# A change to a kernel

A Trainium2 kernel in Tile. Each change is traced through the code before it is run; then its result is given, and at the end why.

## The inputs

From the reference program:

~~~python
D_MODEL = 1024
BATCH = 1
SEQ = 512
DEPTH = 1
GRID_W = 64
CTX_LEN = 256
N_ADA = 6
DIFF_HEADS = 8
DIFF_DH = 64
Q_W = 2 * DIFF_HEADS * DIFF_DH
K_W = 2 * DIFF_HEADS * DIFF_DH
V_W = DIFF_HEADS * 2 * DIFF_DH
ATTN_OUT = V_W
Q_BLK = 128
ROPE_BASE = 10000.0
SGU_CHUNK = 128
SGU_GROUPS = 8
SGU_W = 1024
SGU_GROUP_W = SGU_W // SGU_GROUPS
Z_W = 2 * SGU_W
GATE_W = 2 * D_MODEL
IN_W = Q_W + K_W + V_W + Z_W + GATE_W
PEER_HEADS = 8
PEER_N_KEYS = 128
PEER_N_EXPERTS = PEER_N_KEYS * PEER_N_KEYS
PEER_TOPK = 16
PEER_PK_DIM = 128
PEER_Q_DIM = 2 * PEER_PK_DIM
PEER_BLK = 128
RMS_EPS = 1e-6
kernel_name = 'hybrid_diffattn_sgu_peer_dit_layer'
_drawn_inputs = setup_inputs
def setup_inputs(seed: int = 0) -> dict:
    key = jax.random.key(seed)
    ks = jax.random.split(key, 28)
    D = D_MODEL
    def nrm(k, shape, scale):
        return jax.random.normal(k, shape, jnp.float32) * scale
    return {
        'x': nrm(ks[0], (BATCH, SEQ, D), 1.0),
        'c': nrm(ks[1], (BATCH, D), 1.0),
        'ctx': nrm(ks[2], (BATCH, CTX_LEN, D), 1.0),
        'c_ctx': nrm(ks[3], (D,), 1.0),
        'w_ada': nrm(ks[4], (DEPTH, D, N_ADA * D), 0.2 * D ** -0.5),
        'b_ada': nrm(ks[5], (DEPTH, N_ADA * D), 0.02),
        'g_pre_mix': 1.0 + nrm(ks[6], (DEPTH, D), 0.02),
        'g_post_mix': 1.0 + nrm(ks[7], (DEPTH, D), 0.02),
        'g_pre_ffn': 1.0 + nrm(ks[8], (DEPTH, D), 0.02),
        'g_post_ffn': 1.0 + nrm(ks[9], (DEPTH, D), 0.02),
        'w_in': nrm(ks[10], (DEPTH, D, IN_W), D ** -0.5),
        'b_gate': nrm(ks[11], (DEPTH, GATE_W), 0.02),
        'lambda_q1': nrm(ks[12], (DEPTH, DIFF_DH), 0.1),
        'lambda_k1': nrm(ks[13], (DEPTH, DIFF_DH), 0.1),
        'lambda_q2': nrm(ks[14], (DEPTH, DIFF_DH), 0.1),
        'lambda_k2': nrm(ks[15], (DEPTH, DIFF_DH), 0.1),
        'subln_g': 1.0 + nrm(ks[16], (DEPTH, 2 * DIFF_DH), 0.02),
        'sgu_ln_g': 1.0 + nrm(ks[17], (DEPTH, SGU_W), 0.02),
        'sgu_ln_b': nrm(ks[18], (DEPTH, SGU_W), 0.02),
        'sgu_w': nrm(ks[19], (DEPTH, SGU_GROUPS, SGU_CHUNK, SGU_CHUNK), SGU_CHUNK ** -0.5),
        'sgu_b': 1.0 + nrm(ks[20], (DEPTH, SGU_GROUPS, SGU_CHUNK), 0.02),
        'w_branch_attn': nrm(ks[21], (DEPTH, ATTN_OUT, D), ATTN_OUT ** -0.5),
        'w_branch_sgu': nrm(ks[22], (DEPTH, SGU_W, D), SGU_W ** -0.5),
        'w_out': nrm(ks[23], (DEPTH, D, D), D ** -0.5),
        'peer_w_query': nrm(ks[24], (DEPTH, D, PEER_HEADS * PEER_Q_DIM), D ** -0.5),
        'peer_sub_keys': nrm(ks[25], (DEPTH, 2, PEER_N_KEYS, PEER_PK_DIM), PEER_PK_DIM ** -0.5),
        'peer_u': nrm(ks[26], (DEPTH, PEER_N_EXPERTS, D), D ** -0.5),
        'peer_v': nrm(ks[27], (DEPTH, PEER_N_EXPERTS, D), D ** -0.5),
    }
def setup_inputs(seed=0):
    import zlib
    import numpy as np
    out = dict(_drawn_inputs(seed))
    spreads = {}
    factors = {'g_pre_mix': 6.108,
     'g_post_mix': 7.556,
     'g_pre_ffn': 2.878,
     'g_post_ffn': 8.0,
     'b_gate': 8.0,
     'lambda_q1': 4.827,
     'lambda_k1': 2.951,
     'lambda_q2': 8.0,
     'lambda_k2': 4.675,
     'subln_g': 8.0,
     'sgu_ln_g': 8.0,
     'sgu_ln_b': 8.0,
     'sgu_b': 8.0}
    for name, (base, spread) in spreads.items():
        noise = np.random.default_rng([zlib.crc32(name.encode()), seed]).standard_normal(out[name].shape)
        drawn = base * np.exp(spread * noise) if base else spread * noise
        out[name] = __import__('jax').numpy.asarray(drawn.astype(out[name].dtype))
    for name, factor in factors.items():
        out[name] = (out[name] * factor).astype(out[name].dtype)
    return out
~~~

## The kernel

This version passes the check below. Parts that the changes do not touch are left out, as marked.

~~~python
import math
from collections import deque
from contextlib import ExitStack
import numpy as np
import concourse.bacc as bacc
import concourse.bass as bass
import concourse.tile as tile
from concourse import mybir
from concourse.bass_utils import run_bass_kernel_spmd
from concourse.masks import make_identity
F32 = mybir.dt.float32
F32R = mybir.dt.float32r
BF16 = mybir.dt.bfloat16
I32 = mybir.dt.int32
U32 = mybir.dt.uint32
AF = mybir.ActivationFunctionType
ALU = mybir.AluOpType
AX = mybir.AxisListType
PSUM = bass.MemoryType.PSUM
DRAM = bass.MemoryType.DRAM
P = 128
D = 1024
T = 512
NX = 256
NC_ = 8
NT = 4
GRID_W = 64
TOPK = 16
NH = 8
EPS = 1e-6
LAM_INIT = 0.8 - 0.6 * math.exp(0.0)
NEG = -3.0e38
C_GPM, C_GPOM, C_GPF, C_GPOF, C_ADA, C_GATE, C_SUB = 0, 8, 16, 24, 32, 80, 96
N_COLS = 97
R_C, R_CC, R_LNG, R_LNB, R_SB, R_LAM = 0, 1024, 2048, 3072, 4096, 5120
N_ROWS = 5376
IDX_V, IDX_K, IDX_Q, IDX_ZU, IDX_ZV = 0, 8, 16, 24, 32
IDX_GS, IDX_BS, IDX_GA, IDX_BA, IDX_OUT, IDX_QRY = 40, 48, 56, 64, 72, 80
N_W = 96
NA = 1
NB = NT - NA
TB = NB * P
AHEAD = 3
GCH = 8
NBLK = 128
SPILL = 74
def body(ctx, nc, tc, a, out):
    cp = ctx.enter_context(tc.tile_pool(name="cp", bufs=1))
    sm = ctx.enter_context(tc.tile_pool(name="sm", bufs=4))
    dp = ctx.enter_context(tc.tile_pool(name="dp", bufs=1, space=DRAM))
    wp = ctx.enter_context(tc.tile_pool(name="wp", bufs=3))
    fs = ctx.enter_context(ExitStack())
    fp = fs.enter_context(tc.tile_pool(name="fp", bufs=1))
    hs = ExitStack()
    hp_ = hs.enter_context(tc.tile_pool(name="hp", bufs=1))
    ident = cp.tile([P, P], F32, name="ident")
    make_identity(nc, ident)
    ones = cp.tile([P, P], F32, name="ones")
    nc.vector.memset(ones, 1.0)
    mhalf = cp.tile([P, 1], F32, name="mhalf")
    nc.vector.memset(mhalf, -0.5)
    cols = cp.tile([P, N_COLS], F32, name="cols")
    nc.sync.dma_start(cols, a["cols"])
    xnew_d = dp.tile([NT, P, D], F32, name="xnew_d")
    gS_d = dp.tile([SPILL, P, TB], F32, name="gS_d")
    G_d = dp.tile([NBLK // GCH, P, TB, GCH], F32, name="G_d")
    def rsqrt(o, x, scale, eps):
        n = o.shape[-1]
        nc.vector.tensor_scalar(o, x, scale, eps, op0=ALU.mult, op1=ALU.add)
        nc.gpsimd.tensor_tensor(o, o, mhalf.to_broadcast([P, n]), op=ALU.pow)
    def bcast_row(dst, off, n):
        nc.sync.dma_start(dst, a["rows"][:, off:off + n].to_broadcast([P, n]))
    U_START, U_QRY = (2, 0), ((1, 3), (1, 3))
    n_ahead = SPILL + AHEAD
    LAST = (4, 5, 6, 7, 0, 1, 2, 3)
    def plan():
        for kind in ("w", "w2"):
# ... lines 78 to 106 left out
        for k, kind in enumerate(("q", "w")):
# ... lines 108 to 124 left out
    dest, ready, raws = {}, {}, {}
    RAWS, SPLITS = 4, 3
    state = {"load": 0, "split": 0}
    def w_load(i):
        kind, n = order[i]
        src = {"w": lambda: a["w"][n], "w2": lambda: a["w"][n], "q": lambda: a["w"][n], "a": lambda: a["wada"][n], "u": lambda: a["uT"][n],
               "v": lambda: a["uv"][n * P:(n + 1) * P, D:]}[kind]()
        r = wp.tile([P, D], F32, name="w_raw", tag="w_raw", bufs=RAWS)
        nc.sync.dma_start(r, src)
        raws[i] = r
    def w_split(i):
        r = raws.pop(i)
        if order[i][0] == "a":
            ready[i] = r
            return
        if order[i] in dest:
            hi, lo = dest[order[i]]
        else:
            hi = wp.tile([P, D], F32R, name="w_hi", tag="w_hi", bufs=3)
            lo = wp.tile([P, D], F32R, name="w_lo", tag="w_lo", bufs=3)
        nc.scalar.activation(hi, r, AF.Copy)
        eng = nc.gpsimd if order[i] in on_pool else nc.vector
        eng.tensor_tensor(lo, r, hi.bitcast(F32), op=ALU.subtract)
        ready[i] = (hi, lo)
    def w_ahead(loads, splits):
        while state["load"] < min(loads, len(order)):
            w_load(state["load"])
            state["load"] += 1
        while state["split"] < min(splits, len(order)):
            w_split(state["split"])
            state["split"] += 1
    def w_get(kind, n):
        i = place[kind, n]
        w_ahead(i + RAWS, i + SPLITS)
        return ready.pop(i)
    def mm3(ps, lh, ll, rh, rl, first, last):
        nc.tensor.matmul(ps, lh, rh, start=first, stop=False)
        nc.tensor.matmul(ps, lh, rl, start=False, stop=False)
        nc.tensor.matmul(ps, ll, rh, start=False, stop=last)
    hT = [hp_.tile([P, NC_, T], F32R, name=f"hT{k}") for k in range(2)]
    vnat = fp.tile([P, 6, D], F32, name="vnat", tag="big_a")
    zu_d = dp.tile([8, P, T], F32, name="zu_d")
    gs_d = dp.tile([5, P, T], F32, name="gs_d")
    ga_d = dp.tile([4, P, T], F32, name="ga_d")
    rc_d = dp.tile([1, NX], F32, name="rc_d")
    rows_d = dp.tile([4, D], F32, name="rows_d")
    mod = cp.tile([P, 2, 48], F32, name="mod")
    sil = [fp.tile([P, D], F32, name="sil0")]
    att = ExitStack()
    ap_ = att.enter_context(tc.tile_pool(name="attn1", bufs=1))
    hcT = [ap_.tile([P, NC_, NX], F32R, name=f"hcT{k}") for k in range(2)]
    ET = mybir.EngineType
    by_hand = {ET.Pool, ET.DVE, ET.Activation, ET.PE}
    with tc.manual_schedule(engines=by_hand), tc.tile_pool(name="st0", bufs=1) as s0, tc.tile_pool(name="st0w", bufs=4) as s0w:
        xT = s0.tile([P, NC_, T], F32, name="xT")
        cT = s0.tile([P, NC_, NX], F32, name="cT")
        for c in range(0, NC_, 2):
            nc.sync.dma_start(xT[:, c:c + 2], a["xT"][:, c:c + 2])
        sil.append(s0.tile([P, D], F32, name="sil1"))
        bcast_row(sil[0], R_C, D)
        sca = s0.tile([P, 2, 8], F32, name="sca")
        rb = [s0.tile([P, n], F32, name=f"rb{n}") for n in (T, NX)]
        ws, cn = {}, []
        def ada_load(c):
            for i in (8 + c, c):
                ws[i] = s0w.tile([P, D], F32, name="ada_w", bufs=8)
                nc.sync.dma_start(ws[i], a["wada"][i])
# ... lines 192 to 194 left out
        with tc.tile_pool(name="ps0", bufs=1, space=PSUM) as ps0:
            ssq = s0.tile([P, T], F32, name="ssq")
            for c in range(NC_):
# ... lines 198 to 200 left out
                sq = s0w.tile([P, T], F32, name="sq", bufs=2)
                nc.scalar.activation(sq, xT[:, c], AF.Square)
                nc.vector.tensor_tensor(ssq, ssq, sq, op=ALU.add)
            pss = ps0.tile([P, NT], F32, name="pss")
# ... lines 205 to 207 left out
            rx = s0.tile([P, NT], F32, name="rx")
            nc.vector.tensor_scalar(rx, pss, 1.0 / D, EPS, op0=ALU.mult, op1=ALU.add)
            nc.gpsimd.tensor_tensor(rx, rx, mhalf.to_broadcast([P, NT]), op=ALU.pow)
            pr = ps0.tile([P, T], F32, name="prb")
# ... lines 212 to 214 left out
        def ctx_norm():
            rc = s0.tile([P, 2], F32, name="rc")
            for i in range(2):
                nc.scalar.activation(cn[i], cn[i], AF.Square, accum_out=rc[:, i:i + 1])
            rsqrt(rc, rc, 1.0 / D, EPS)
            nc.sync.dma_start(rc_d.rearrange("o (i p) -> p (o i)", p=P), rc)
            nc.sync.dma_start(rb[1], rc_d.to_broadcast([P, NX]))
            nc.scalar.activation(sil[1], sil[1], AF.Silu)
        def dots(c, k):
            for i in (8 + c, c):
                junk = s0w.tile([P, D], BF16, name="ada_j", bufs=1)
                nc.vector.scalar_tensor_tensor(junk, ws[i], 1.0, sil[k], op0=ALU.mult, op1=ALU.mult,
                                               accum_out=mod[:, k, i:i + 1])
            both = mod[:, k, c:16:8]
            nc.vector.tensor_tensor(both, both, cols[:, C_ADA + c:C_ADA + 16:8], op=ALU.add)
            nc.vector.scalar_tensor_tensor(sca[:, k, c:c + 1], mod[:, k, 8 + c:9 + c], 1.0, cols[:, C_GPM + c:C_GPM + c + 1],
                                           op0=ALU.add, op1=ALU.mult)
        def norm(c, k):
            nc.gpsimd.tensor_tensor((xT, cT)[k][:, c], (xT, cT)[k][:, c], rb[k], op=ALU.mult)
        def modulate(c, k):
            src, dst = ((xT, hT), (cT, hcT))[k]
            nc.scalar.activation(src[:, c], src[:, c], AF.Identity, bias=mod[:, k, c:c + 1], scale=sca[:, k, c:c + 1])
            nc.scalar.activation(dst[0][:, c], src[:, c], AF.Copy)
            nc.gpsimd.tensor_tensor(dst[1][:, c], src[:, c], dst[0][:, c].bitcast(F32), op=ALU.subtract)
        with tc.tile_pool(name="psv", bufs=1, space=PSUM) as psv:
            def v_part(kind, src, tiles, row0, ahead):
                pv = [psv.tile([P, 512], F32, name=f"pv{i}") for i in range(2 * tiles)]
# ... lines 242 to 287 left out
            def ahead_ctx(c):
                if c == 0:
                    norm(NC_ - 2, 1)
                    norm(NC_ - 1, 1)
                    modulate(NC_ - 3, 1)
                    modulate(NC_ - 2, 1)
                    dots(NC_ - 1, 1)
                    modulate(NC_ - 1, 1)
            v_part("w", hT, NT, 0, ahead_x)
            v_part("w2", hcT, 2, NT, ahead_ctx)
    onat = fp.tile([P, NT, D], F32, name="onat", tag="big_b")
    with att, tc.tile_pool(name="at1", bufs=1) as a1, tc.tile_pool(name="at2", bufs=2) as a2, \
            tc.tile_pool(name="pss", bufs=1, space=PSUM) as pss, \
            tc.tile_pool(name="psp", bufs=2, space=PSUM) as psp, tc.tile_pool(name="psb", bufs=1, space=PSUM) as psb:
        lamr = a1.tile([P, 256], F32, name="lamr")
        bcast_row(lamr, R_LAM, 256)
        ld = a1.tile([P, 64], F32, name="ld")
        le = a1.tile([P, 2], F32, name="le")
# ... lines 306 to 309 left out
        nlam = a1.tile([P, 1], F32, name="nlam")
        nc.vector.tensor_tensor(nlam, le[:, 1:2], le[:, 0:1], op=ALU.subtract)
        nc.vector.tensor_scalar_add(nlam, nlam, -LAM_INIT)
        ropeC = a1.tile([P, T], F32, name="ropeC")
        nc.sync.dma_start(ropeC, a["rope"][0])
        ropeS = a1.tile([P, T], F32, name="ropeS")
        nc.sync.dma_start(ropeS, a["rope"][1])
        ENG_QR = nc.gpsimd
        ENG_KR = nc.vector
        ENG_QL = nc.gpsimd
        ENG_KL = nc.vector
        qs, ks, raws_ = {}, {}, {}
        later = []
        own = (slice(0, 64), slice(64, 128))
        def hi_lo(hi, lo, src, eng=nc.vector):
            nc.scalar.activation(hi, src, AF.Copy)
            eng.tensor_tensor(lo, src, hi.bitcast(F32), op=ALU.subtract)
        def proj(j):
            ks[j] = a2.tile([P, 2, 2, T + NX], F32R, name="ks")
            for part in (2, 0, 1):
# ... lines 330 to 332 left out
                ps = psp.tile([P, 512], F32, name="ps_proj")
# ... lines 334 to 342 left out
                raw = a2.tile([P, T], F32, name="rp_raw")
                nc.scalar.activation(raw, ps, AF.Copy)
                sw = a2.tile([P, T], F32, name="rp_sw", bufs=1)
# ... lines 346 to 351 left out
        def parts(j, part, ps):
# ... lines 353 to 363 left out
            qs[j] = a2.tile([P, 2, T], F32R, name="qs")
            ql = a2.tile([P, T], F32R, name="ql", bufs=1)
# ... lines 366 to 369 left out
        def plain(w, dst):
            wh, wl = w_get("w", w)
            ps = psp.tile([P, 512], F32, name="ps_proj")
            for c in range(NC_):
                w = slice(c * P, c * P + P)
                mm3(ps, wh[:, w], wl[:, w], hT[0][:, c], hT[1][:, c], c == 0, c == NC_ - 1)
            o = a2.tile([P, T], F32, name="plain")
            nc.scalar.activation(o, ps, AF.Copy)
            nc.sync.dma_start(dst, o)
        plains = [(IDX_ZU + g, zu_d[g]) for g in range(8)] + [(IDX_GS + n, gs_d[n]) for n in range(5)]
        def scores(j, t):
            ps = pss.tile([P, 2, T + NX], F32, name="ps_s")
# ... lines 382 to 387 left out
            mx = sm.tile([P, 2], F32, name="mx")
            nc.vector.reduce_max(mx, ps, axis=AX.X)
            nc.vector.tensor_scalar_mul(mx, mx, -0.125)
            E = a2.tile([P, 2, T + NX], F32, name="E")
            z = sm.tile([P, 2], F32, name="z", bufs=10)
# ... lines 393 to 395 left out
            rz = sm.tile([P, 2], F32, name="rz", bufs=10)
            nc.vector.reciprocal(rz, z)
            w = sm.tile([P, 1], F32, name="wz")
# ... lines 399 to 402 left out
        def av_t(j, t, E, rz):
            pt = psb.tile([P, 6, P], F32, name="ps_t", bufs=1)
            for k in range(6):
                nc.tensor.transpose(pt[:, k], E[:, 0, k * P:k * P + P], ident)
            aT = a2.tile([P, 6, P], F32, name="aT")
            nc.scalar.activation(aT[:, 0:3], pt[:, 0:3], AF.Copy)
            nc.vector.tensor_copy(aT[:, 3:6], pt[:, 3:6])
            return j, t, aT, rz
        def av(j, t, aT, rz):
            if t == 0:
                st["o"] = psb.tile([P, NT, P], F32, name="ps_o", bufs=1)
                st["ss"] = sm.tile([P, NT], F32, name="o_ss", bufs=2)
                st["rz"] = sm.tile([P, NT], F32, name="o_rz", bufs=2)
# ... lines 416 to 419 left out
            junk = a2.tile([P, P], F32, name="o_j")
            nc.scalar.activation(junk, po[:, t], AF.Square, scale=rz[:, 0:1], accum_out=st["ss"][:, t:t + 1])
            if t == NT - 1:
                r = sm.tile([P, NT], F32, name="o_r", bufs=2)
# ... lines 424 to 432 left out
        AV_AT = 1.4
        PER = 6.6
# ... lines 435 to 461 left out
    mg = [fp.tile([P, NC_, T], F32R, name="mg0", tag="big_a"), None]
    with tc.tile_pool(name="sg1", bufs=1) as s1, tc.tile_pool(name="sg2", bufs=2) as s2:
        vln = s1.tile([P, NT, D], F32, name="vln", tag="x16")
        lng = s1.tile([P, D], F32, name="lng")
        lnb = s1.tile([P, D], F32, name="lnb")
        sgb = s1.tile([P, 8, P], F32, name="sgb")
        wsT = s1.tile([P, 8, P], F32, name="wsT")
        big = [s1.tile([P, NC_, T], F32R, name=f"sT{k}", tag=f"big{k}") for k in range(2)]
        with tc.tile_pool(name="pz", bufs=1, space=PSUM) as pzp, tc.tile_pool(name="pu", bufs=2, space=PSUM) as pu:
            us = {}
            def z_u(g):
                us[g] = s2.tile([P, T], F32, name="u_g", bufs=3)
                nc.sync.dma_start(us[g], zu_d[g])
                nc.scalar.activation(us[g], us[g], AF.Gelu)
            LN_POOL = 0
            ZU = 2
            zs = s1.tile([P, NT, 2], F32, name="zs")
            for half in range(2):
                pz = [pzp.tile([P, 512], F32, name=f"pz{t}") for t in range(NT)]
# ... lines 481 to 499 left out
            for t in range(NT):
                v = vln[:, t]
                s = sm.tile([P, 1], F32, name="ln_s")
                nc.vector.tensor_tensor(s, zs[:, t, 0:1], zs[:, t, 1:2], op=ALU.add)
                nc.vector.tensor_scalar_mul(s, s, -1.0 / D)
                junk = s2.tile([P, D], BF16, name="ln_j", bufs=1)
                ss = sm.tile([P, 1], F32, name="ln_ss")
# ... lines 507 to 512 left out
            def product(w, src, name):
                wh, wl = w_get("w", w)
                pg = pu.tile([P, T], F32, name=name)
                for c in range(NC_):
                    w = slice(c * P, c * P + P)
                    mm3(pg, wh[:, w], wl[:, w], src[0][:, c], src[1][:, c], c == 0, c == NC_ - 1)
                return pg
            def gate_logits(k, n, away=None):
                pg = product((IDX_GS, IDX_GA)[k] + n, hT, "ps_g")
                g = gates[k, n] = s2.tile([P, T], F32, name="gate", bufs=6)
                nc.scalar.activation(g, pg, AF.Copy)
                if away is not None:
                    nc.sync.dma_start(away, gates.pop((k, n)))
            def gate(k, n, away):
                if (k, n) not in gates:
                    gates[k, n] = s2.tile([P, T], F32, name="gate", bufs=6)
                    nc.sync.dma_start(gates[k, n], away[n])
                b = C_GATE + 8 * (1 - k) + n
                nc.scalar.activation(gates[k, n], gates[k, n], AF.Sigmoid, bias=cols[:, b:b + 1])
                return gates.pop((k, n))
            def mix(g):
                u = us.pop(g)
                pm = pu.tile([P, NT, P], F32, name="ps_m")
                for t in range(NT):
                    nc.tensor.matmul(pm[:, t], vln[:, t, g * P:g * P + P], wsT[:, g], start=True, stop=True)
                m = s2.tile([P, NT, P], F32, name="m_g", bufs=1)
                nc.vector.tensor_tensor(m, pm, sgb[:, g:g + 1].to_broadcast([P, NT, P]), op=ALU.add)
                mf = m.rearrange("p a b -> p (a b)")
                nc.vector.tensor_tensor(mf, mf, u, op=ALU.mult)
                nc.scalar.activation(big[0][:, g], mf, AF.Copy)
                nc.vector.tensor_tensor(big[1][:, g], mf, big[0][:, g].bitcast(F32), op=ALU.subtract)
# ... lines 544 to 551 left out
            msgu = s1.tile([P, NC_, T], F32, name="msgu", tag="x16")
            def ada_late(i):
                w = w_get("a", i)
                junk = s2.tile([P, D], BF16, name="ln_j", bufs=1)
                nc.vector.scalar_tensor_tensor(junk, w, 1.0, sil[0], op0=ALU.mult, op1=ALU.mult,
                                               accum_out=mod[:, 0, i:i + 1])
# ... lines 558 to 563 left out
            oT = [s1.tile([P, NC_, T], F32R, name=f"oT{k}", tag=f"big{k}") for k in range(2)]
            subg = s1.tile([P, 1], F32, name="subg")
            nc.vector.tensor_scalar_mul(subg, cols[:, C_SUB:C_SUB + 1], 1.0 - LAM_INIT)
            for j in range(NH):
                po = pu.tile([P, T], F32, name="ps_ot", tag="ps_m")
# ... lines 569 to 575 left out
            mg[1] = fp.tile([P, NC_, T], F32R, name="mg1", tag="big_b")
# ... lines 577 to 591 left out
            pm = pu.tile([32, P], F32, name="pm_rows", tag="ps_m")
            nc.tensor.transpose(pm, m[:, 16:48], ident)
            mrow = s2.tile([32, P], F32, name="mrow", bufs=1)
            nc.scalar.activation(mrow, pm, AF.Copy)
            nc.sync.dma_start(rows_d.rearrange("k (c p) -> (k c) p", p=P), mrow)
    hs.close()
    late = ctx.enter_context(tc.tile_pool(name="late", bufs=1, side="right"))
    h2B = [late.tile([P, NC_, TB], F32R, name=f"h2B{k}") for k in range(2)]
    h2A = [late.tile([P, D], F32, name=f"h2A{t}") for t in range(NA)]
    eidx = late.tile([P, NA, P], I32, name="eidx")
    gate = late.tile([P, NT, P], F32, name="gate")
    psu = ctx.enter_context(tc.tile_pool(name="psu", bufs=2, space=PSUM))
    ctx.enter_context(tc.manual_schedule(engines=by_hand))
    with tc.tile_pool(name="o1", bufs=1) as o1, tc.tile_pool(name="o2", bufs=2) as o2:
        rowt = {}
        for i, k in enumerate(("gg1", "sh2", "gsc2")):
            t = o1.tile([P, D], F32, name=f"row_{k}")
            nc.sync.dma_start(t, rows_d[i:i + 1].to_broadcast([P, D]))
            rowt[k] = t
        w1 = [[o1.tile([P, D], F32R, name=f"wo{c2}{k}") for k in range(2)] for c2 in range(4)]
        for c2 in range(4):
            dest["w", IDX_OUT + 4 + c2] = w1[c2]
        y0 = o1.tile([P, NT, 512], F32, name="y0")
        ssy = o1.tile([P, NT, 2], F32, name="ssy")
        rowt["x"] = []
        with tc.tile_pool(name="py", bufs=1, space=PSUM) as pyp:
            py = [pyp.tile([P, 512], F32, name=f"py{t}") for t in range(NT)]
            for c2 in range(4):
                wh, wl = w_get("w", IDX_OUT + c2)
                for cc in range(2):
                    c = c2 * 2 + cc
                    r = slice(cc * 512, cc * 512 + 512)
                    for t in range(NT):
                        q = slice(t * P, t * P + P)
                        mm3(py[t], mg[0][:, c, q], mg[1][:, c, q], wh[:, r], wl[:, r], c == 0, c == NC_ - 1)
            for t in range(NT):
                nc.vector.tensor_copy(y0[:, t], py[t])
                junk = o2.tile([P, 512], BF16, name="y_j", bufs=1)
                nc.scalar.activation(junk, py[t], AF.Square, accum_out=ssy[:, t, 0:1])
            p1, xt, yn, h2, ss = {}, {}, {}, {}, {}
            def product_y(t):
                q = slice(t * P, t * P + P)
                p1[t] = pyp.tile([P, 512], F32, name="p1", bufs=2)
                for c in range(NC_):
                    if t == 0 and c % 2 == 0:
                        w_get("w", IDX_OUT + 4 + c // 2)
                    wh, wl = w1[c // 2]
                    r = slice((c % 2) * 512, (c % 2) * 512 + 512)
                    mm3(p1[t], mg[0][:, c, q], mg[1][:, c, q], wh[:, r], wl[:, r], c == 0, c == NC_ - 1)
            def norm_y(t):
                xt[t] = o2.tile([P, D], F32, name="x_nat")
                nc.sync.dma_start(xt[t], a["x"][t])
                junk = o2.tile([P, 512], BF16, name="y_j", bufs=1)
                nc.scalar.activation(junk, p1[t], AF.Square, accum_out=ssy[:, t, 1:2])
                r1 = sm.tile([P, 1], F32, name="r1")
                nc.vector.tensor_tensor(r1, ssy[:, t, 0:1], ssy[:, t, 1:2], op=ALU.add)
                rsqrt(r1, r1, 1.0 / D, EPS)
                yn[t] = o2.tile([P, D], F32, name="yn")
                for h, src in enumerate((y0[:, t], p1.pop(t))):
                    r = slice(h * 512, h * 512 + 512)
                    nc.vector.scalar_tensor_tensor(yn[t][:, r], src, r1, rowt["gg1"][:, r], op0=ALU.mult, op1=ALU.mult)
            def x_new(t):
                x, y = xt[t], yn[t]
                nc.vector.tensor_tensor(x, x, y, op=ALU.add)
                nc.sync.dma_start(xnew_d[t], x)
                ss[t] = sm.tile([P, 1], F32, name="ss2")
                nc.scalar.activation(y, x, AF.Square, accum_out=ss[t])
                rsqrt(ss[t], ss[t], 1.0 / D, EPS)
            def norm_h2(t):
                h2[t] = o2.tile([P, D], F32, name="h2") if t < NB else h2A[t - NB]
                nc.vector.scalar_tensor_tensor(h2[t], xt[t], ss[t], rowt["gsc2"], op0=ALU.mult, op1=ALU.mult)
                nc.vector.tensor_tensor(h2[t], h2[t], rowt["sh2"], op=ALU.add)
            def turn_h2(t):
                for half in range(2):
                    pt = pyp.tile([P, 4, P], F32, name="ps_h2t", tag=f"py{t % 2 * 2 + half}")
                    for c in range(4):
                        cc = half * 4 + c
                        nc.tensor.transpose(pt[:, c], h2[t][:, cc * P:cc * P + P], ident)
                    s = slice(half * 4, half * 4 + 4)
                    q = slice(t * P, t * P + P)
                    nc.scalar.activation(h2B[0][:, s, q], pt, AF.Copy)
                    nc.vector.tensor_tensor(h2B[1][:, s, q], pt, h2B[0][:, s, q].bitcast(F32), op=ALU.subtract)
            for t in range(NT):
                product_y(t)
                if t < NT - 1:
                    norm_y(t)
                    x_new(t)
                if t:
                    norm_h2(t - 1)
                if t > 1:
                    turn_h2(t - 2)
            turn_h2(NB - 1)
            norm_y(NT - 1)
            x_new(NT - 1)
            norm_h2(NT - 1)
    fs.close()
    ring = ctx.enter_context(tc.tile_pool(name="ring", bufs=AHEAD + 2))
    ge = ctx.enter_context(tc.tile_pool(name="ge", bufs=1))
    acc = [ge.tile([P, D], F32, name=f"acc{t}") for t in range(NA)]
    def u_pass(b):
        wh, wl = w_get("u", b)
        ps = psu.tile([P, TB], F32, name="ps_u")
        for c in range(NC_):
            w = slice(c * P, c * P + P)
            mm3(ps, wh[:, w], wl[:, w], h2B[0][:, c], h2B[1][:, c], c == 0, c == NC_ - 1)
        g = ring.tile([P, TB], F32, name="gS")
        nc.scalar.activation(g, ps, AF.Gelu)
        if b < SPILL:
            nc.sync.dma_start(gS_d[b], g)
            return None
        return g
    def gelu_back(b):
        if gS[b] is None:
            gS[b] = ring.tile([P, TB], F32, name="gS")
            nc.sync.dma_start(gS[b], gS_d[b])
    LEAD = 3
    ADV_Q = (2.2, 4.4)
    PICKS_G, PICKS_V = 0.2, 0.26
    RESERVE = 0
    UA = 1
    UB = 1
    G_TO = 42
    G_FROM = 12
# ... lines 715 to 717 left out
    def fetch(t, k):
        g = ge.tile([P, 2 * D], F32, name="uv", bufs=LEAD + 2)
        nc.gpsimd.indirect_dma_start(out=g, out_offset=None, in_=a["uv"],
                                     in_offset=bass.IndirectOffsetOnAxis(ap=eidx[:, t - NB, k:k + 1], axis=0))
        return t, k, g
    def activate(t, k, g):
        act = sm.tile([P, 1], F32, name="act")
        junk = ge.tile([P, D], BF16, name="dj")
        nc.vector.scalar_tensor_tensor(junk, g[:, :D], 1.0, h2A[t - NB], op0=ALU.mult, op1=ALU.mult, accum_out=act)
        nc.scalar.activation(act, act, AF.Gelu)
        nc.vector.tensor_tensor(act, act, gate[:, t, k:k + 1], op=ALU.mult)
        return t, k, g, act
    def accumulate(t, k, g, act):
        if k == 0:
            nc.vector.tensor_scalar_mul(acc[t - NB], g[:, D:], act)
        else:
            nc.vector.scalar_tensor_tensor(acc[t - NB], g[:, D:], act, acc[t - NB], op0=ALU.mult, op1=ALU.add)
    def gather_step():
        if pend[0] is not None:
            accumulate(*pend[0])
            pend[0] = None
        if len(coming) == LEAD or (coming and not steps):
            pend[0] = activate(*coming.pop(0))
        if steps:
            coming.append(fetch(*steps.pop(0)))
    def gather_to(share):
        while steps and n_steps - len(steps) < n_steps * share:
            gather_step()
    gS = {}
    with tc.tile_pool(name="k1", bufs=1, side="right") as k1:
        iota_i = k1.tile([P, P], I32, name="iota_i")
        nc.gpsimd.iota(iota_i, pattern=[[1, P]], base=0, channel_multiplier=0)
        iota = k1.tile([P, P], F32, name="iota")
        nc.vector.tensor_copy(iota, iota_i)
        iota16 = iota[:, :TOPK]
        keysT = k1.tile([P, 2, P], F32, name="keysT")
        nc.sync.dma_start(keysT, a["keysT"])
        val = [k1.tile([P, 16, TOPK], F32, name=f"val{t}") for t in range(NT)]
        idx = [k1.tile([P, 16, TOPK], U32, name=f"idx{t}") for t in range(NT)]
        rq = [k1.tile([P, 16], F32, name=f"rq{t}") for t in range(NT)]
        S = {}
        def top16(v, ix, src, n):
            rp = k1.tile([P, P], F32, name="rp", bufs=2)
            nc.vector.max(v[:, 0:8], src)
            nc.vector.match_replace(rp[:, :n], v[:, 0:8], src, NEG)
            nc.vector.max(v[:, 8:16], rp[:, :n])
            nc.vector.max_index(ix[:, 0:8], v[:, 0:8], src)
            nc.vector.max_index(ix[:, 8:16], v[:, 8:16], rp[:, :n])
        def sides(n, t):
            s = S.pop((n, t))
            for i in range(4):
                top16(val[t][:, n * 4 + i], idx[t][:, n * 4 + i], s[:, i], P)
                yield 1.1
        def merge(t, pool, ef):
            v = val[t].rearrange("p (h s) k -> p h s k", s=2)
            nc.vector.tensor_tensor(val[t], val[t], rq[t].unsqueeze(2).to_broadcast([P, 16, TOPK]), op=ALU.mult)
            cand = k1.tile([P, NH, 112], F32, name="cand")
# ... lines 775 to 780 left out
            best = k1.tile([P, NH, TOPK], F32, name="best")
            pos = k1.tile([P, NH, TOPK], U32, name="pos")
# ... lines 783 to 787 left out
            ij = k1.tile([P, 2, NH, TOPK], F32, name="ij")
            t0 = k1.tile([P, NH, TOPK], U32, name="t0")
            t1 = k1.tile([P, NH, TOPK], F32, name="t1")
# ... lines 791 to 800 left out
            idxf = k1.tile([P, 16, TOPK], F32, name="idxf")
# ... lines 802 to 804 left out
            for p in range(2):
                for hh in range(0, NH, 4):
                    eq = pool.tile([P, 4, TOPK, TOPK], F32, name="eq", bufs=1)
# ... lines 808 to 814 left out
                if p == 0:
                    z = sm.tile([P, NH], F32, name="gz")
# ... lines 817 to 820 left out
            if t >= NB:
                e = k1.tile([P, NH, TOPK], F32, name="e")
# ... lines 823 to 826 left out
        def next_u():
            if nu[0] < n_ahead:
                gS[nu[0]] = u_pass(nu[0])
                nu[0] += 1
        efs, done = {}, set()
        todo = deque(), deque()
        def rest(t):
            efs[t] = k1.tile([P, 2, NH, TOPK], F32, name="ef", bufs=2)
            yield from merge(t, k1, efs[t])
            done.add(t)
        def advance(us):
            while us > 0 and any(todo):
                q = todo[0] or todo[1]
                d = next(q[0], None)
                if d is None:
                    q.popleft()
                else:
                    us -= d
            return any(todo)
        with tc.tile_pool(name="pq", bufs=1, space=PSUM) as pq, \
                tc.tile_pool(name="kq", bufs=2, side="right") as k2:
            for _ in range(U_START[0]):
                next_u()
            hA = [[k2.tile([P, NC_, P], F32R, name=f"hA{t}{k}", bufs=1) for k in range(2)] for t in range(NA)]
            for t in range(NA):
                for half in range(2):
                    pT = pq.tile([P, 4, P], F32, name="ps_qT")
# ... lines 854 to 859 left out
            def h2T(k, c, t):
                return h2B[k][:, c, t * P:t * P + P] if t < NB else hA[t - NB][k][:, c]
            def scores_of(n, qn, tiles):
                ready_q = None
                for t in tiles + [None]:
                    if ready_q is not None:
                        u, qT = ready_q
                        psc = pq.tile([P, 4, P], F32, name="ps_sc")
                        for i in range(4):
                            nc.tensor.matmul(psc[:, i], qT[:, i], keysT[:, i % 2], start=True, stop=True)
                        S[n, u] = k1.tile([P, 4, P], F32, name="S", bufs=6)
# ... lines 871 to 874 left out
                    if t is not None:
                        pT = pq.tile([P, 4, P], F32, name="ps_qT")
                        for i in range(4):
                            nc.tensor.transpose(pT[:, i], qn[t][:, i], ident)
                        qT = k2.tile([P, 4, P], F32, name="qT")
                        nc.scalar.activation(qT, pT, AF.Copy)
                        ready_q = t, qT
                        for i in range(4):
                            junk = k2.tile([P, P], F32, name=f"qj{i % 2}", bufs=1)
# ... lines 884 to 890 left out
            for k, (kind, tiles) in enumerate((("q", [NB, 0]), ("w", [1, 2]))):
                for n in range(4):
                    ps = {t: pq.tile([P, 512], F32, name=f"ps_q{i}{n % 2}") for i, t in enumerate(tiles)}
# ... lines 894 to 905 left out
                    for t in tiles:
                        qn[t] = k2.tile([P, 4, P], F32, name="qn", bufs=4)
# ... lines 908 to 912 left out
        with tc.tile_pool(name="pg", bufs=3, space=PSUM) as pgp, tc.tile_pool(name="k2", bufs=2, side="right") as k2:
            stg = {}
            pks, oas, obs = {}, {}, {}
            def picks_of(t):
                while t not in pks:
                    while t not in done:
                        advance(1.0)
                    ef = efs.pop(t)
                    pt = pgp.tile([P, 3, P], F32, name="ps_pk", bufs=1)
                    for k in range(2):
                        nc.tensor.transpose(pt[:, k], ef[:, k].rearrange("p h k -> p (h k)"), ident)
                    nc.tensor.transpose(pt[:, 2], gate[:, t], ident)
                    pks[t] = k2.tile([P, 3, P], F32, name="pk")
                    nc.scalar.activation(pks[t], pt, AF.Copy)
                return pks[t]
            def one_hots_a(t, o, part):
                if part == 0:
                    pk = picks_of(t)
                    oas[t, o] = k2.tile([P, 8, P], F32, name="oh_a", bufs=3)
                    nc.gpsimd.tensor_tensor(oas[t, o], pk[:, 1, o * 8:o * 8 + 8].unsqueeze(2).to_broadcast([P, 8, P]),
                                            iota.unsqueeze(1).to_broadcast([P, 8, P]), op=ALU.subtract)
                else:
                    oa = oas[t, o]
                    nc.scalar.activation(oa, oa, AF.Square)
                    nc.scalar.activation(oa, oa, AF.Relu, scale=-1.0, bias=ones[:, 0:1])
            def one_hots_b(t, o):
                t0 = o * 8
                pk = picks_of(t)
                ob = obs[t, o] = k2.tile([P, 8, P], F32, name="oh_b")
                for i in range(8):
                    nc.vector.tensor_scalar(ob[:, i], iota, pk[:, 0, t0 + i:t0 + i + 1], pk[:, 2, t0 + i:t0 + i + 1],
                                            op0=ALU.is_equal, op1=ALU.mult)
            def gate_matrix(t, o):
                oa, ob = oas.pop((t, o)), obs.pop((t, o))
                if o % 2 == 0:
                    stg[0] = k2.tile([P, NBLK // GCH, 16, GCH], F32, name="stg")
                for q in range(2):
                    pG = pgp.tile([P, 4, P], F32, name="ps_G")
# ... lines 951 to 988 left out
    with tc.tile_pool(name="e1", bufs=2, side="right") as e1, \
            tc.tile_pool(name="po", bufs=1, space=PSUM) as pop:
        gg2 = e1.tile([P, D], F32, name="gg2", bufs=1)
        def finish(t, src, xn):
            ss = sm.tile([P, 2], F32, name="ss3")
            junk = e1.tile([P, D], BF16, name="dj2", bufs=1)
# ... lines 995 to 997 left out
            r = sm.tile([P, 1], F32, name="r3")
            nc.vector.tensor_tensor(r, ss[:, 0:1], ss[:, 1:2], op=ALU.add)
            rsqrt(r, r, 1.0 / D, EPS)
            o = e1.tile([P, D], F32, name="fin")
# ... lines 1002 to 1005 left out
        def x_back(t):
            xn = e1.tile([P, D], F32, name="xne", bufs=NT)
            nc.sync.dma_start(xn, xnew_d[t])
            return xn
        po = [pop.tile([P, D], F32, name=f"po{t}") for t in range(NB)]
        Gc = {}
        def g_load(c):
            if c < NBLK // GCH:
                Gc[c] = e1.tile([P, TB, GCH], F32, name="Gc")
                nc.sync.dma_start(Gc[c], G_d[c])
        def a_parts(b):
            at = e1.tile([P, TB], F32, name="at")
            nc.vector.tensor_tensor(at, gS.pop(b), Gc[b // GCH][:, :, b % GCH], op=ALU.mult)
            ah = e1.tile([P, TB], F32R, name="ah", bufs=3)
            nc.scalar.activation(ah, at, AF.Copy)
            al = e1.tile([P, TB], F32R, name="al", bufs=3)
            nc.vector.tensor_tensor(al, at, ah.bitcast(F32), op=ALU.subtract)
            return ah, al
        def v_pass(b, wh, wl, ah, al, ts, halves=range(2)):
            for t in ts:
                q = slice(t * P, t * P + P)
                for half in halves:
                    r = slice(half * 512, half * 512 + 512)
                    mm3(po[t][:, r], ah[:, q], al[:, q], wh[:, r], wl[:, r], b == 0, b == NBLK - 1)
# ... lines 1030 to 1083 left out
def kernel(x, c, ctx, c_ctx, w_ada, b_ada, g_pre_mix, g_post_mix, g_pre_ffn, g_post_ffn,
# ... lines 1085 to 1087 left out
    A = np.asarray
    x, ctx = A(x)[0], A(ctx)[0]
    w_in, w_out = A(w_in)[0], A(w_out)[0]
    def col(v):
        return A(v).reshape(-1, P).T
    def coltiles(w):
        n = w.shape[1] // P
        return w.reshape(8, P, n, P).transpose(2, 1, 0, 3).reshape(n, P, D)
    def rowhalves(w):
        n = w.shape[1] // 512
        return w.reshape(4, 2, P, n, 512).transpose(3, 0, 2, 1, 4).reshape(4 * n, P, D)
    q, k, v = w_in[:, :1024], w_in[:, 1024:2048], w_in[:, 2048:3072]
    zu, zv = w_in[:, 3072:4096], w_in[:, 4096:5120]
    ga, gs = w_in[:, 5120:6144], w_in[:, 6144:7168]
    w = np.concatenate([
        v.reshape(8, P, D), coltiles(k), coltiles(q), coltiles(zu), rowhalves(zv), coltiles(gs), coltiles(A(w_branch_sgu)[0]),
        coltiles(ga), coltiles(A(w_branch_attn)[0]), rowhalves(w_out), rowhalves(A(peer_w_query)[0])], axis=0)
    ins = {
        "x": x.reshape(NT, P, D),
        "ctx": ctx.reshape(2, P, D),
        "xT": x.T.reshape(NC_, P, T).transpose(1, 0, 2),
        "ctxT": ctx.T.reshape(NC_, P, NX).transpose(1, 0, 2),
        "cols": np.concatenate([col(g_pre_mix[0]), col(g_post_mix[0]), col(g_pre_ffn[0]), col(g_post_ffn[0]),
                                col(b_ada[0]), col(b_gate[0]), col(subln_g[0])], axis=1),
        "rows": np.concatenate([A(c)[0], A(c_ctx), A(sgu_ln_g)[0], A(sgu_ln_b)[0], A(sgu_b)[0].reshape(-1),
                                A(lambda_q1)[0], A(lambda_k1)[0], A(lambda_q2)[0], A(lambda_k2)[0]])[None],
        "wada": A(w_ada)[0].T.reshape(48, P, D),
        "w": w,
        "wsT": A(sgu_w)[0].transpose(2, 0, 1),
# ... lines 1117 to 1123 left out
    for name, arr in ins.items():
        arr = np.ascontiguousarray(arr)
        arrays["in_" + name] = arr
        aps[name] = nc.dram_tensor("in_" + name, arr.shape, mybir.dt.from_np(arr.dtype), kind="ExternalInput").ap()
    o = nc.dram_tensor("out_0", (NT, P, D), F32, kind="ExternalOutput").ap()
# ... lines 1129 to 1133 left out
~~~

## The check

Each version is built for the chip and then run in the instruction-level simulator with its race detector on. The run must end, and the outputs must be finite and agree with the reference within bounds. A version can fail by a data race, a semaphore race, a deadlock, NaN or inf, wrong values, a read of memory that it has not written, or a refusal by the build. The simulator fills memory that was never written with NaN and refuses most reads of bytes that still belong to an earlier tile. Tile gives a tile its slot at its first write; tiles of one tag take their slots in the order in which the code first writes them, while other ready work may be reordered; a deadlock over slots is found when the kernel is built.

## Change 1, to the kernel above

~~~diff
--- before.py
+++ after.py
@@ -153,9 +153,9 @@
         while state["split"] < min(splits, len(order)):
             w_split(state["split"])
             state["split"] += 1
-    def w_get(kind, n):
+    def w_get(kind, n, splits=SPLITS):
         i = place[kind, n]
-        w_ahead(i + RAWS, i + SPLITS)
+        w_ahead(i + RAWS, i + splits)
         return ready.pop(i)
     def mm3(ps, lh, ll, rh, rl, first, last):
         nc.tensor.matmul(ps, lh, rh, start=first, stop=False)
@@ -608,79 +608,63 @@
             t = o1.tile([P, D], F32, name=f"row_{k}")
             nc.sync.dma_start(t, rows_d[i:i + 1].to_broadcast([P, D]))
             rowt[k] = t
-        w1 = [[o1.tile([P, D], F32R, name=f"wo{c2}{k}") for k in range(2)] for c2 in range(4)]
-        for c2 in range(4):
-            dest["w", IDX_OUT + 4 + c2] = w1[c2]
-        y0 = o1.tile([P, NT, 512], F32, name="y0")
-        ssy = o1.tile([P, NT, 2], F32, name="ssy")
-        rowt["x"] = []
+        KEPT = 6
+        for c in range(KEPT):
+            dest["w", IDX_OUT + c] = [o1.tile([P, D], F32R, name=f"wo{c}{k}") for k in range(2)]
         with tc.tile_pool(name="py", bufs=1, space=PSUM) as pyp:
-            py = [pyp.tile([P, 512], F32, name=f"py{t}") for t in range(NT)]
-            for c2 in range(4):
-                wh, wl = w_get("w", IDX_OUT + c2)
-                for cc in range(2):
-                    c = c2 * 2 + cc
-                    r = slice(cc * 512, cc * 512 + 512)
-                    for t in range(NT):
-                        q = slice(t * P, t * P + P)
-                        mm3(py[t], mg[0][:, c, q], mg[1][:, c, q], wh[:, r], wl[:, r], c == 0, c == NC_ - 1)
-            for t in range(NT):
-                nc.vector.tensor_copy(y0[:, t], py[t])
-                junk = o2.tile([P, 512], BF16, name="y_j", bufs=1)
-                nc.scalar.activation(junk, py[t], AF.Square, accum_out=ssy[:, t, 0:1])
-            p1, xt, yn, h2, ss = {}, {}, {}, {}, {}
-            def product_y(t):
-                q = slice(t * P, t * P + P)
-                p1[t] = pyp.tile([P, 512], F32, name="p1", bufs=2)
-                for c in range(NC_):
-                    if t == 0 and c % 2 == 0:
-                        w_get("w", IDX_OUT + 4 + c // 2)
-                    wh, wl = w1[c // 2]
-                    r = slice((c % 2) * 512, (c % 2) * 512 + 512)
-                    mm3(p1[t], mg[0][:, c, q], mg[1][:, c, q], wh[:, r], wl[:, r], c == 0, c == NC_ - 1)
+            y, xt, yn, ss = {}, {}, {}, {}
+            wo = []
+            def product_y(c, tiles):
+                wh, wl = wo[c]
+                for t in tiles:
+                    q = slice(t * P, t * P + P)
+                    for half in range(2):
+                        r = slice(half * 512, half * 512 + 512)
+                        mm3(y[t][:, r], mg[0][:, c, q], mg[1][:, c, q], wh[:, r], wl[:, r], c == 0, c == NC_ - 1)
             def norm_y(t):
                 xt[t] = o2.tile([P, D], F32, name="x_nat")
                 nc.sync.dma_start(xt[t], a["x"][t])
-                junk = o2.tile([P, 512], BF16, name="y_j", bufs=1)
-                nc.scalar.activation(junk, p1[t], AF.Square, accum_out=ssy[:, t, 1:2])
+                yn[t] = o2.tile([P, D], F32, name="yn") if t < NB else h2A[t - NB]
                 r1 = sm.tile([P, 1], F32, name="r1")
-                nc.vector.tensor_tensor(r1, ssy[:, t, 0:1], ssy[:, t, 1:2], op=ALU.add)
+                nc.scalar.activation(yn[t], y[t], AF.Square, accum_out=r1)
                 rsqrt(r1, r1, 1.0 / D, EPS)
-                yn[t] = o2.tile([P, D], F32, name="yn")
-                for h, src in enumerate((y0[:, t], p1.pop(t))):
-                    r = slice(h * 512, h * 512 + 512)
-                    nc.vector.scalar_tensor_tensor(yn[t][:, r], src, r1, rowt["gg1"][:, r], op0=ALU.mult, op1=ALU.mult)
+                nc.vector.scalar_tensor_tensor(yn[t], y.pop(t), r1, rowt["gg1"], op0=ALU.mult, op1=ALU.mult)
             def x_new(t):
-                x, y = xt[t], yn[t]
-                nc.vector.tensor_tensor(x, x, y, op=ALU.add)
-                nc.sync.dma_start(xnew_d[t], x)
+                nc.vector.tensor_tensor(xt[t], xt[t], yn[t], op=ALU.add)
+                nc.sync.dma_start(xnew_d[t], xt[t])
                 ss[t] = sm.tile([P, 1], F32, name="ss2")
-                nc.scalar.activation(y, x, AF.Square, accum_out=ss[t])
+                nc.scalar.activation(yn[t], xt[t], AF.Square, accum_out=ss[t])
                 rsqrt(ss[t], ss[t], 1.0 / D, EPS)
             def norm_h2(t):
-                h2[t] = o2.tile([P, D], F32, name="h2") if t < NB else h2A[t - NB]
-                nc.vector.scalar_tensor_tensor(h2[t], xt[t], ss[t], rowt["gsc2"], op0=ALU.mult, op1=ALU.mult)
-                nc.vector.tensor_tensor(h2[t], h2[t], rowt["sh2"], op=ALU.add)
+                nc.vector.scalar_tensor_tensor(yn[t], xt[t], ss[t], rowt["gsc2"], op0=ALU.mult, op1=ALU.mult)
+                nc.vector.tensor_tensor(yn[t], yn[t], rowt["sh2"], op=ALU.add)
             def turn_h2(t):
-                for half in range(2):
-                    pt = pyp.tile([P, 4, P], F32, name="ps_h2t", tag=f"py{t % 2 * 2 + half}")
-                    for c in range(4):
-                        cc = half * 4 + c
-                        nc.tensor.transpose(pt[:, c], h2[t][:, cc * P:cc * P + P], ident)
-                    s = slice(half * 4, half * 4 + 4)
-                    q = slice(t * P, t * P + P)
-                    nc.scalar.activation(h2B[0][:, s, q], pt, AF.Copy)
-                    nc.vector.tensor_tensor(h2B[1][:, s, q], pt, h2B[0][:, s, q].bitcast(F32), op=ALU.subtract)
-            for t in range(NT):
-                product_y(t)
-                if t < NT - 1:
-                    norm_y(t)
-                    x_new(t)
-                if t:
-                    norm_h2(t - 1)
-                if t > 1:
-                    turn_h2(t - 2)
-            turn_h2(NB - 1)
+                pt = pyp.tile([P, NC_, P], F32, name="ps_h2t", tag="py1" if t < 2 else "py2")
+                for c in range(NC_):
+                    nc.tensor.transpose(pt[:, c], yn[t][:, c * P:c * P + P], ident)
+                q = slice(t * P, t * P + P)
+                nc.scalar.activation(h2B[0][:, :, q], pt, AF.Copy)
+                nc.vector.tensor_tensor(h2B[1][:, :, q], pt, h2B[0][:, :, q].bitcast(F32), op=ALU.subtract)
+            for t in range(2):
+                y[t] = pyp.tile([P, D], F32, name=f"py{t}")
+            for c in range(NC_):
+                wo.append(w_get("w", IDX_OUT + c, 2 if c == NC_ - 1 else SPLITS))
+                product_y(c, range(2))
+            for t in range(2):
+                norm_y(t)
+                x_new(t)
+            for t in range(2, NT):
+                y[t] = pyp.tile([P, D], F32, name="py2" if t == 2 else "py3", tag=f"py{2 if t == 2 else 0}")
+                for c in range(NC_):
+                    product_y(c, [t])
+                if t == 2:
+                    norm_h2(0)
+                    norm_h2(1)
+                    norm_y(2)
+                    x_new(2)
+                    norm_h2(2)
+            for t in range(NB):
+                turn_h2(t)
             norm_y(NT - 1)
             x_new(NT - 1)
             norm_h2(NT - 1)
@@ -1101,7 +1085,7 @@
     ga, gs = w_in[:, 5120:6144], w_in[:, 6144:7168]
     w = np.concatenate([
         v.reshape(8, P, D), coltiles(k), coltiles(q), coltiles(zu), rowhalves(zv), coltiles(gs), coltiles(A(w_branch_sgu)[0]),
-        coltiles(ga), coltiles(A(w_branch_attn)[0]), rowhalves(w_out), rowhalves(A(peer_w_query)[0])], axis=0)
+        coltiles(ga), coltiles(A(w_branch_attn)[0]), w_out.reshape(8, P, D), rowhalves(A(peer_w_query)[0])], axis=0)
     ins = {
         "x": x.reshape(NT, P, D),
         "ctx": ctx.reshape(2, P, D),
~~~

### Trace

1. The diff, in order.
- `w_get` gains `splits=SPLITS`, which bounds how far `w_split` runs ahead. It touches tags `w_hi` and `w_lo`, 3 slots each.
- `w1`, `y0` and `ssy` leave pool `o1`. `dest` now names `IDX_OUT + c` for c = 0..5, with twelve 4 KiB tiles.
- Accumulators become `[P, D]`: tags `py0`, `py1`, `py2`, two banks each. Tag `p1` goes.
- `product_y(c, tiles)` reads `wo[c]`. `norm_y`, `x_new`, `norm_h2` share `yn[t]`. `h2` and `y_j` go.
- `turn_h2` turns all 8 chunks into a two-bank tile on `py1` or `py2`.
- The driving loop runs tiles 0 and 1 by chunk, then tile 2, then tile 3.
- On the host, `rowhalves(w_out)` becomes `w_out.reshape(8, P, D)`.

2. Host layout. Entry c of `w_out.reshape(8, P, D)` holds rows c*128 + p and all 1024 columns. `product_y` pairs it with `mg[k][:, c, q]` and splits the columns with `r` at 0 and 512. Contraction index and output columns agree. There are still 8 entries, so `IDX_QRY` = 80 stays right.

3. PSUM. `psu` takes 2 slots of 384 fp32, one bank each: 2 banks. `py0`, `py1`, `py2` take 2 banks each: 6. The sum is 8, which fits. Each matmul writes 512 fp32 in one bank. `first_mm` clears the has_written bits of that whole bank on the written quadrants (the Trainium skill, "PSUM — Partial Sum Buffer"). The two halves sit in different banks, so neither group clears the other. In `turn_h2`, chunks 0..3 and 4..7 each fill one bank, and transposes accumulate nothing.

4. SBUF. `o1` was 12 + 32 + 8 KiB plus 32 bytes and is now 12 + 48 = 60 KiB. `o2` was `x_nat` 8, `yn` 8, `h2` 8, `y_j` 1 = 25 KiB and is now 16. The old sum is about 77 KiB, the new one 76. Space does not grow.

5. Does `yn` with 2 slots cover three tiles? t = 0, 1, 2 draw from `o2`; t = 3 uses `h2A[0]`. `yn[2]` is first written by the Square in `norm_y(2)`, and it needs `yn[0]` released. The last reader of `yn[0]` is `turn_h2(0)` on TensorE, written later in the code. TensorE order is: tile 2 products, tile 3 products, `turn_h2(0)`. Tile 3 needs slot `py0`, freed by `norm_y(0)`. `turn_h2(0)` needs `py1`, freed by `norm_y(1)`, and `yn[0]` from `norm_h2(0)`, which stands before `norm_y(2)`. None of these waits on the ScalarE Square of tile 2. The Square waits long, but the chain ends. The second write to `py1`, in `turn_h2(1)`, waits for the ScalarE copy and VectorE subtract of `turn_h2(0)`; those follow `norm_y(2)`, which has been freed by then.

6. `x_nat`, 2 slots: `xt[2]` needs `xt[0]`, last read by `norm_h2(0)` before `norm_y(2)`. `xt[3]` needs `xt[1]`, last read by `norm_h2(1)`. Both readers precede. The store to `xnew_d` is on the sync queue and needs only `x_new`'s add.

7. Operands. `nc.vector.scalar_tensor_tensor(yn[t], y.pop(t), r1, rowt["gg1"])` has one PSUM tensor input, which is the allowed count. The subtract in `turn_h2` has one too. Pool instructions touch only `o` and `mhalf` in SBUF.

8. Which weights really go to `dest`? `w_split` decides at split time: `if order[i] in dest`. The entries for `IDX_OUT + 0..5` are made on entering the `o1` block. Every earlier `w_get` ran `w_ahead(i + RAWS, i + SPLITS)` with SPLITS = 3, which splits indices up to i + 2. `plan` is left out, so the exact order is not printed. The first products of this block ask for `IDX_OUT + 0`, and everything ordered ahead of it belongs to the sections before. Taking the eight output weights as consecutive after those, the last earlier get has i = OUT0 - 1. Its call has already split OUT0 and OUT0 + 1, when `dest` did not hold them.

9. So c = 0 and c = 1 hold ring slots of `w_hi` and `w_lo`, and `ready` returns those. Tiles `wo00`, `wo01`, `wo10`, `wo11` are never written. In the old code only `IDX_OUT + 4..7` were in `dest`, two entries or more beyond the reach of the look-ahead, so this could not arise.

10. Ring by hand. Name the slots A, B, C, with the last earlier ring weight at most in A. c = 0 takes B and c = 1 takes C. c = 2..5 are split at the gets of c = 0..3 and go to `dest`. The get of c = 4 splits c = 6, which is not in `dest` and takes A. The get of c = 5 splits c = 7, also not in `dest`, and it needs B, thus c = 0 released.

11. When is c = 0 released? `wo[0]` is read by `product_y(0, range(2))`, by `product_y(0, [2])` and by `product_y(0, [3])`. The last two stand after the whole first loop, whose last trip is `product_y(7, range(2))`. TensorE is in `by_hand`, so its order is the code's order. `product_y(7, ...)` waits for the ScalarE write of c = 7's `hi`; that write waits for slot B; slot B waits for tile 3's read of c = 0, behind `product_y(7, ...)` on TensorE. The cycle closes.

12. Does `splits=2` at c = 7 break the cycle? The get of c = 6 already raised `state["split"]` to i6 + 3 = i7 + 2, and the argument only keeps the count there. c = 7 itself was split at the get of c = 5. The argument guards against one split too many, under the assumption that just two output weights live in the ring. Here four do: 0, 1, 6 and 7, with three slots.

13. Could hidden order save it? Two unrelated entries between the last earlier get and OUT0 would be needed, consumed later than OUT0. Entries of kind "a" feed `mod`, whose rows are transposed before this block, so they are consumed earlier and trigger look-ahead themselves. Nothing printed supports such a gap.

14. Weighing. Layout, banks, space and the `yn` and `x_nat` rotations hold. The fault met first is the slot cycle on `w_hi` and `w_lo` from `dest` being filled after c = 0 and 1 were split. It holds on every schedule with TensorE order fixed, provided the unseen `plan` keeps the weights in use order. The forecast is a deadlock over slots, found at build.

Verdict before the run: it deadlocks (chance of passing: 10 in 100).

### Result

The version deadlocked.

~~~text
DeadlockException: Deadlock detected!
Tile w_hi_5425 (needed by I-5427, InstActivation from kernel.py::145) is waiting for a slot of tag 'w_hi' (without tag= or offset=, a tile's tag is its name) of pool 'wp' (bufs=3); all of that tag's slots are held by w_hi_5244, w_hi_5275, w_hi_5407.
Tile x_nat_5554 (needed by I-5555, InstDMACopy from kernel.py::626) is waiting for a slot of tag 'x_nat' (without tag= or offset=, a tile's tag is its name) of pool 'o2' (bufs=2); all of that tag's slots are held by x_nat_5473, x_nat_5487.
Tile w_raw_5705 (needed by I-5706, InstDMACopy from kernel.py::133) is waiting for a slot of tag 'w_raw' (without tag= or offset=, a tile's tag is its name) of pool 'wp' (bufs=4); all of that tag's slots are held by w_raw_5405, w_raw_5423, w_raw_5441, w_raw_5459.
If the tiles on a line above must be live at the same time, raise bufs= for their tag or give some of them another tag.
  line 1113, in kernel: with tile.TileContext(nc) as tc, ExitStack() as es:
~~~

## Trying a fix

Steps 8 to 11 found it: `w_hi_5425` is c = 7, and `w_hi_5244`, `w_hi_5275`, `w_hi_5407` are c = 0, 1 and 6. The `x_nat` and `w_raw` lines follow. `dest` must name the six weights split after it is filled, c = 2 to 7.

~~~diff
--- before.py
+++ after.py
@@ -610,5 +610,5 @@
             rowt[k] = t
         KEPT = 6
-        for c in range(KEPT):
+        for c in range(NC_ - KEPT, NC_):
             dest["w", IDX_OUT + c] = [o1.tile([P, D], F32R, name=f"wo{c}{k}") for k in range(2)]
         with tc.tile_pool(name="py", bufs=1, space=PSUM) as pyp:
~~~

c = 0 and 1 keep two ring slots until tile 3 has read them. c = 2 to 7 go to twelve `wo` tiles, still 48 KiB. The get of c = 6 splits one following weight into the third slot, and `splits=2` at c = 7 asks for no more. The risk is a fault the deadlock hid, in the `yn` or `py1` rotation, where TensorE alone must free ScalarE. Traced in order, that chain ends, so a pass is likely. Chance of passing: 89 in 100.

The patched version passed the check.

The run confirms the choice of c = 2 to 7; it was not made on a chip. The patch cures the fault for the check, adding no wait and giving up no part of the change. "`dest` must name the six" is too strong: five slots each for `w_hi` and `w_lo` would also break this cycle, if the space allows. The c numbers and the "one following weight" rest on the left-out `plan`.

## Why change 1 failed

The rule is slots against live tiles in program order: of the tiles that hold a tag's slots, at least one must have a last use that does not itself wait, through data, slots or hand-kept engine order, for the tile that waits for a slot of that tag. Standing later in the code is not enough to break this: `turn_h2(0)` reads `yn[0]` after the write of `yn[2]` in the code, but does not wait for it. It comes from Tile's slot allocation.

Before the change `dest` held only `IDX_OUT + 4` to `IDX_OUT + 7`, beyond the reach of the look-ahead. The four output weights in the ring were each used in one trip of the loop and then released.

On a chip. The build stops while the instructions are being ordered, so no program exists and nothing reaches a chip.

The trace in hindsight. Steps 8 to 11 decided it and hold. Steps 8 and 13 rested on the left-out `plan`; the result bears out that two output weights were split ahead. Step 12's reading of `splits=2` matches the patched version, which leaves exactly two output weights in the ring.

Step 7's "Pool instructions touch only `o` and `mhalf`" is false as stated. `w_split` can also choose `nc.gpsimd`, reading `r` and `hi` and writing `lo`, all in SBUF; how `on_pool` is filled is not printed.

The `yn` and `x_nat` rotations of steps 5 and 6 stand unchanged in the patched version, which passed.

To carry over. When tiles of a look-ahead ring are redirected to a fixed home by a table filled late, check which entries were already split before the table existed. Then count the ring tiles live until their last reader in hand-kept engine order against the slots.
